# A change to a kernel

A Trainium2 kernel in Tile. Each change is traced through the code before it is run; then its result is given, and at the end why.

## The inputs

From the reference program:

~~~python
D_MODEL = 1024
BATCH = 1
SEQ = 512
DEPTH = 2
GRID_W = 64
CTX_LEN = 256
N_EVEN = (DEPTH + 1) // 2
N_ODD = DEPTH // 2
HEAD_DIM_A = 64
E_A = D_MODEL
HEADS_A = E_A // HEAD_DIM_A
E_B = D_MODEL
LORA_W = 64
LORA_A = 64
SHORT_CONV = 3
E_C = 2 * D_MODEL
CONF_CONV = 31
PROJ_EVEN = 4 * E_A + 4 * E_B
EVEN_SPLITS = [E_A, 2 * E_A, 3 * E_A, 4 * E_A, 4 * E_A + E_B, 4 * E_A + 2 * E_B, 4 * E_A + 3 * E_B]
RMS_EPS = 1e-6
LN_EPS = 1e-5
GN_EPS = 64e-5
kernel_name = "hybrid_rwkv7_shortconv_conformer_dit"
_drawn_inputs = setup_inputs
def setup_inputs(seed: int = 0) -> dict:
    key = jax.random.key(seed)
    ks = iter(jax.random.split(key, 40))
    nrm = lambda shape, s: jax.random.normal(next(ks), shape, jnp.float32) * s
    uni = lambda shape, lo, hi: jax.random.uniform(next(ks), shape, jnp.float32, lo, hi)
    D = D_MODEL
    return {
        "x": nrm((BATCH, SEQ, D), 1.0),
        "c": nrm((BATCH, D), 1.0),
        "ctx": nrm((BATCH, CTX_LEN, D), 1.0),
        "c_ctx": nrm((D,), 1.0),
        "mod_w": nrm((DEPTH, D, 3 * D), 0.5 * D ** -0.5),
        "mod_b": nrm((DEPTH, 3 * D), 0.01),
        "g_pre": 1.0 + nrm((DEPTH, D), 0.02),
        "g_post": 1.0 + nrm((DEPTH, D), 0.02),
        "ev_w_in": nrm((N_EVEN, D, PROJ_EVEN), D ** -0.5),
        "ev_w_out": nrm((N_EVEN, E_A + E_B, D), (E_A + E_B) ** -0.5),
        "ev_mu_rkv": uni((N_EVEN, 3, E_A), 0.0, 1.0),
        "ev_mu_wa": uni((N_EVEN, 2, D), 0.0, 1.0),
        "ev_w0": uni((N_EVEN, 2, E_A), -6.0, -0.5),
        "ev_w1": nrm((N_EVEN, 2, D, LORA_W), D ** -0.5),
        "ev_w2": nrm((N_EVEN, 2, LORA_W, E_A), 0.5 * LORA_W ** -0.5),
        "ev_a0": nrm((N_EVEN, 2, E_A), 0.1),
        "ev_a1": nrm((N_EVEN, 2, D, LORA_A), D ** -0.5),
        "ev_a2": nrm((N_EVEN, 2, LORA_A, E_A), 0.5 * LORA_A ** -0.5),
        "ev_k_k": 0.85 + nrm((N_EVEN, E_A), 0.05),
        "ev_k_a": 1.0 + nrm((N_EVEN, E_A), 0.05),
        "ev_r_k": nrm((N_EVEN, 2, HEADS_A, HEAD_DIM_A), 0.1),
        "ev_lnx_w": 1.0 + nrm((N_EVEN, E_A), 0.02),
        "ev_lnx_b": nrm((N_EVEN, E_A), 0.01),
        "ev_sc_w": nrm((N_EVEN, SHORT_CONV, E_B), SHORT_CONV ** -0.5),
        "od_w_in": nrm((N_ODD, D, 3 * E_C), D ** -0.5),
        "od_dw_w": nrm((N_ODD, CONF_CONV, E_C), CONF_CONV ** -0.5),
        "od_dw_b": nrm((N_ODD, E_C), 0.01),
        "od_ln_w": 1.0 + nrm((N_ODD, E_C), 0.02),
        "od_ln_b": nrm((N_ODD, E_C), 0.01),
        "od_w_out": nrm((N_ODD, E_C, D), E_C ** -0.5),
    }
def setup_inputs(seed=0):
    import zlib
    import numpy as np
    out = dict(_drawn_inputs(seed))
    spreads = {}
    factors = {'mod_b': 3.266,
     'g_pre': 3.867,
     'g_post': 6.965,
     'ev_mu_wa': 3.896,
     'ev_w1': 6.425,
     'ev_w2': 6.448,
     'ev_a0': 7.632,
     'ev_k_k': 22.088,
     'ev_k_a': 2.817,
     'ev_lnx_w': 200.0,
     'ev_lnx_b': 200.0,
     'od_dw_b': 8.0,
     'od_ln_w': 133.541,
     'od_ln_b': 200.0,
     'ctx': 3.237,
     'c_ctx': 7.036}
    for name, (base, spread) in spreads.items():
        noise = np.random.default_rng([zlib.crc32(name.encode()), seed]).standard_normal(out[name].shape)
        drawn = base * np.exp(spread * noise) if base else spread * noise
        out[name] = __import__('jax').numpy.asarray(drawn.astype(out[name].dtype))
    for name, factor in factors.items():
        out[name] = (out[name] * factor).astype(out[name].dtype)
    return out
~~~

## The kernel

This version passes the check below. Parts that the changes do not touch are left out, as marked.

~~~python
import math
from contextlib import ExitStack, nullcontext
import concourse.bass as bass
import concourse.tile as tile
from concourse import mybir
from concourse._compat import with_exitstack
F32 = mybir.dt.float32
F32R = mybir.dt.float32r
AF = mybir.ActivationFunctionType
ALU = mybir.AluOpType
PSUM = bass.MemoryType.PSUM
DRAM = bass.MemoryType.DRAM
P = 128
D = 1024
KT = 8
SEQ = 512
CTX = 256
TOK = CTX + SEQ
NPAIR = 8
CH = 64
NCTX = CTX // CH
NLAT = SEQ // CH
NCH = NCTX + NLAT
EC = 2048
NDFT = 79
NPROD = 119
LIGHT_AFTER = ((0, None, 0), (None, 1, 4))
HEAVY_AFTER = ((3, None, 3, 2), (5, None, None, None))
CONV_AFTER = (0, 2, 7, 6)
PA_ORDER = ((0, 1), (1, 0), (1, 1), (0, 0))
HEAVY = ("ANB", "ANBV")
STAGE = ("KLSMHVvF", "OPLSMHF", "OSPLMHFC")
FILL_R = (0, 0, 2, 3, 4, 4, 4, 4)
FILL_Z = (0, 1, 1, 1, 3, 3, 3, 3)
ZR = (slice(0, 64), slice(64, 128))
KAPPA = math.exp(-0.5)
RMS_EPS = 1e-6
LN_EPS = 1e-5
GN_EPS = 64e-5
COLS = ([("c", 8), ("c_ctx", 8)],
# ... lines 41 to 45 left out
def kernel_body(ctx: ExitStack, tc: tile.TileContext, I: dict, out: bass.AP):
    nc = tc.nc
    V, S, G, T = nc.vector, nc.scalar, nc.gpsimd, nc.tensor
    def mm(o, lhsT, rhs, start, stop):
        env["pe"] = T.matmul(o, lhsT, rhs, start=start, stop=stop)
        return env["pe"]
    def mm3(o, ah, al, bh, bl, start, stop, go=mm):
        go(o, ah, bh, start, False)
        go(o, ah, bl, False, False)
        go(o, al, bh, False, stop)
    cp = ctx.enter_context(tc.tile_pool(name="cp", bufs=1))
    dp = ctx.enter_context(tc.tile_pool(name="dp", bufs=1, space=DRAM))
    def const(name, shape, dt=F32):
        return cp.tile(shape, dt, tag=name, name=name)
    ident = const("ident", [P, P])
# ... lines 61 to 77 left out
    for gi, grp in enumerate(COLS):
        colt.append(const(f"cols{gi}", [P, sum(n for _, n in grp)]))
        off = 0
        for nm, n in grp:
            colpos[nm] = (gi, off, n)
            off += n
    def col(nm, j, n=1):
        gi, off, _ = colpos[nm]
        return colt[gi][:, off + j : off + j + n]
    s2 = const("s2", [P, KT, 2])
    modc0 = const("modc0", [P, 16, 2])
    gsc0 = const("gsc0", [P, 8, 2])
# ... lines 90 to 93 left out
    ysp = dp.tile([16, P, SEQ], F32, tag="ysp", name="ysp")
    psp = dp.tile([NPAIR, 4, P, SEQ], F32, tag="psp", name="psp")
    x1d = dp.tile([4, P, D], F32, tag="x1d", name="x1d")
    h0d = dp.tile([NPAIR, P, P], F32, tag="h0d", name="h0d")
    dwd = dp.tile([NPROD, EC], F32, tag="dwd", name="dwd")
    gvd = dp.tile([2, D], F32, tag="gvd", name="gvd")
    ps = ctx.enter_context(tc.tile_pool(name="ps", bufs=1, space=PSUM))
    w_in = I["ev_w_in"][0]
    wo = I["ev_w_out"][0]
    ORDER = list(range(8, 16)) + list(range(8))
    env = {"lo": V, "first": False}
    def bank(name, tag):
        return ps.tile([P, 512], F32, tag=tag, name=name, bufs=2 if tag in ("at", "zo") else 1)
    def hilo(src, raw, hi, lo, eng=nc.sync):
        if eng:
            eng.dma_start(raw if len(src.shape) == 2 else raw.rearrange("p (k c) -> p k c", c=src.shape[2]), src)
        else:
            raw = src
        S.copy(hi, raw)
        env["lo"].tensor_tensor(out=lo, in0=raw, in1=hi, op=ALU.subtract)
        return hi, lo
    def outproj(m0, tags, ks, held, early=lambda k: (None, None, None), between={}):
        acc = [[bank(f"o{m0 + m}{n}", tags[2 * m + n]) for n in range(2)] for m in range(2)]
        for k in ks:
            y, yr, ws = early(k)
            if y is None:
                y = op.tile([P, 512], F32R, tag="y", name=f"y{m0}_{k}", bufs=4)
# ... lines 121 to 123 left out
            else:
                if yr is None:
                    yr = op.tile([P, 256], F32, tag="yr", name=f"yr{m0}_{k}", bufs=4)
                hilo(ysp[k, :, m0 * P : m0 * P + 2 * P], yr, yh, yl)
            if k not in held:
                if ws is None:
                    ws = [op.tile([P, D], F32, tag="wr", name=f"wr{m0}_{k}", bufs=3)] + [
                        op.tile([P, D], F32R, tag="w", name=f"w{x}{m0}_{k}", bufs=6) for x in "hl"]
                held[k] = hilo(wo[k * P : (k + 1) * P, :], *ws)
            wh, wl = held[k]
            for m in range(2):
                ms = slice(m * P, (m + 1) * P)
                for n in range(2):
                    ns = slice(n * 512, n * 512 + 512)
                    mm3(acc[m][n], yh[:, ms], yl[:, ms], wh[:, ns], wl[:, ns], k == ks[0], k == ks[-1])
            if k in between:
                between[k]()
        return acc
    l0, rs = ExitStack(), ExitStack()
    flip = {"mm": 0, "at": 0}
    I32 = mybir.dt.int32
    RMAGIC = float(0x5F3759DF - (1 << 22) - (1 << 31))
    def ps_mm(name):
        flip["mm"] ^= 1
        return ps.tile([P, 512], F32, tag=f"mm{flip['mm']}", name=name)
    def ps_at(name):
        return ps.tile([P, 512], F32, tag="at", name=name, bufs=2)
    cvp = l0.enter_context(tc.tile_pool(name="cvp", bufs=1, reuse_waits="tile"))
    hlp = rs.enter_context(tc.tile_pool(name="hlp", bufs=1, reuse_waits="tile", side="right"))
    wp = rs.enter_context(tc.tile_pool(name="wp", bufs=2, reuse_waits="tile", side="right"))
    wk = l0.enter_context(tc.tile_pool(name="wk", bufs=1, reuse_waits="tile"))
    NBUF = {"tmp": 3, "bon": 3, "AR": 6, "BK": 2, "BKt": 4, "UV": 2, "E": 2, "PC0": 4, "PC1": 4, "rnq": 2,
            "H": 2}
    SIZE = {"AR": D, "BK": 1536, "BKt": D, "UV": 2 * D, "O": 768, "X": D, "E": 4 * D, "P": 528, "H": 256, "HP": 256,
            "h0": 256, "PC0": 8, "PC1": 8, "rnq": 48, "xtmp": 144}
    def w(tag, name, dt=F32):
        return wk.tile([P, SIZE.get(tag, 512)], dt, tag=tag, name=name, bufs=NBUF.get(tag, 1))
    def ch3(t, x=CH):
        return t.rearrange("p (c x) -> p c x", x=x)
    def small(name, shape):
        return cvp.tile(shape, F32, tag=name, name=name)
# ... lines 165 to 174 left out
    mwB = [cvp.tile([P, SEQ], F32, tag=f"{t}{z}", name=f"mwb{t}{z}") for t in ("tanhl", "xal") for z in range(2)]
    lorl = []
    hlat = tuple(hlp.tile([P, KT, SEQ], F32R, tag=t, name=t) for t in ("hlh", "hll"))
    hlp.tile([P, 8], F32, tag="pad", name="padh")
    E0 = w("E", "hctx", F32R).rearrange("p (a k c) -> p a k c", a=2, k=KT)
    hch, hcl = E0[:, 0], E0[:, 1]
    E1 = w("E", "ectx")
    G.memset(sg[:, :, 0:66:65], 0.0)
    uhs = [ps.tile([P, 512], F32, tag=f"uh{i}", name=f"uh{i}") for i in range(2)]
    half = {}
    def hc(nmh, j):
        return hcol[:, half[nmh] + j : half[nmh] + j + 1]
    def start():
        def rows(gi, eng):
            rw = w(("P", "kk", "kd", "a")[gi], f"rows{gi}")
            n_all = 0
            for nm, n in COLS[gi]:
                src = colsrc[nm]
                while len(src.shape) > 1:
                    src = src.rearrange("a b -> (a b)" if len(src.shape) == 2 else "a b c -> (a b c)")
                eng.dma_start(rw[n_all : n_all + n, 0:P], src.rearrange("(a b) -> a b", b=P))
                n_all += n
            return rw, n_all
        def turn(gi, rw, n_all):
            pt = ps_at(f"rowsT{gi}")
            T.transpose(pt[:, :n_all], rw[:n_all, 0:P], ident[:n_all, :n_all])
            V.tensor_copy(colt[gi], pt[:, :n_all])
        turn(0, *rows(0, nc.scalar))
        S.activation(s2[:, :, 0], col("c", 0, 8), AF.Silu)
        S.activation(s2[:, :, 1], col("c_ctx", 0, 8), AF.Silu)
        dft = w("xtmp", "dft")[:31, :NPROD]
        tokt = [w("AR", f"tok{j}") for j in range(6)]
        for j in range(6):
            nc.sync.dma_start(tokt[j], I["ctx"][0, j * P : (j + 1) * P, :] if j < 2 else
                              I["x"][0, (j - 2) * P : (j - 1) * P, :])
        uvt = [w("UV", f"uvt{k}") for k in range(2)]
        mws = [E1[:, D * q : D * q + D] for q in range(4)] + [w("X", "mw4"), uvt[1][:, D : 2 * D]]
        hp = [t[:, 0:D] for t in uvt] + [w(t, f"hp{k}")[:, 0:D] for k, t in enumerate(("BKt",) * 4 + ("BK",) * 2)]
        for j in range(6):
            rs = ss6[:, 8 + j : 9 + j]
            sq_ = S.activation(hp[7], tokt[j], AF.Square, accum_out=ss6[:, j : j + 1])
            S.activation(rs, ss6[:, j : j + 1], AF.Sqrt, bias=epsr[:, 0:1], scale=1.0 / D)
            V.reciprocal(rs, rs)
            V.tensor_scalar(out=tokt[j], in0=tokt[j], scalar1=rs, scalar2=None, op0=ALU.mult)
        nc.gpsimd.dma_start(dft, I["dft"])
        whs = []
        for n in range(4):
            ns = slice(n * 512, n * 512 + 512)
            dww = w("lwh", "dww3") if n == 3 else cvp.tile([P, SEQ], F32, tag=("cg", "yb", "gz")[n], name=f"dww{n}")
            nc.gpsimd.dma_start(dww[:31], I["od_dw_w"][0, :, ns])
            pw = ps_mm(f"pwh{n}")
            mm(pw[:NPROD], dft, dww[:31], True, True)
            wh = w(("k_", "v_", "r_", "lwl")[n], f"wh{n}")
            with tc.issue_after(sq_.ins):
                S.copy(wh[:NPROD], pw[:NPROD])
            whs.append((ns, wh))
        rws = [rows(gi, nc.gpsimd) for gi in (1, 2, 3)]
        for ns, wh in whs:
            nc.gpsimd.dma_start(dwd[0 : NPROD - 1, ns], wh[: NPROD - 1])
        nc.gpsimd.dma_start(dwd[NPROD - 1 : NPROD, :], I["od_dw_b"])
        mp = ps.tile([P, 512], F32, tag="zo", name="mp", bufs=2)
        V.memset(mp, 0.0)
        mps = []
        for kt in range(KT):
            mwk = []
            for b in range(2):
                mw = mws[(2 * kt + b) % 6]
                env["last"] = nc.sync.dma_start(mw, I["mod_w"][0, kt * P : (kt + 1) * P, b * D : b * D + D])
                mwk.append(mw)
            go = pinned()
            for q in (2, 3, 0, 1):
                mp_ = go(mp[32 * q : 32 * q + 2, :], s2[:, kt, :], mwk[q // 2][:, q % 2 * 512 : q % 2 * 512 + 512],
                         kt == 0, kt == KT - 1)
            mps.append(mp_.ins)
        with tc.issue_after(env["last"].ins):
            first_w["k0"] = load_w(8, "k0")
            first_w["k1"] = early_w(9, mws[1])
        with tc.issue_after(mps[4]):
            for gi in range(3):
                turn(gi + 1, *rws[gi])
        mrow = E1[:, 0:512]
        V.tensor_copy(mrow[:, 0:256], mp[:, 0:256])
        S.copy(mrow[:, 256:512], mp[:, 256:512])
        mt = ps_at("mt")
        for j in range(4):
            T.transpose(mt[:, j * P : (j + 1) * P], mrow[:, j * P : (j + 1) * P], ident)
        V.tensor_tensor(out=modc0.rearrange("p (q j) b -> p q j b", q=4),
                        in0=mt.rearrange("p (j q x) -> p q j x", j=4, q=4)[:, :, :, 0:2],
                        in1=col("mod_b0", 0, 16).rearrange("p (q j) -> p q j", q=4).unsqueeze(3).to_broadcast([P, 4, 4, 2]),
                        op=ALU.add)
        V.scalar_tensor_tensor(out=gsc0, in0=modc0[:, 8:16, :], scalar=1.0,
                               in1=col("g_pre0", 0, 8).unsqueeze(2).to_broadcast([P, 8, 2]),
                               op0=ALU.add, op1=ALU.mult)
        for kt in range(KT):
            for c0, cn in ((0, 1), (257, 2), (771, 1)):
                G.memset(hp[kt][:, c0 : c0 + cn], 0.0)
        for kt in range(KT):
            for (j0, nj, o0) in ((0, 2, 1), (2, 4, 259)):
                pt = ps_mm(f"xt{kt}_{j0}")
                with tc.issue_after(mps[min(kt + 2, KT - 1)]):
                    for j in range(nj):
                        T.transpose(pt[:, j * P : (j + 1) * P], tokt[j0 + j][:, kt * P : (kt + 1) * P], ident)
                S.copy(hp[kt][:, o0 : o0 + nj * P], pt[:, : nj * P])
        for (z, n, d0) in ((1, CTX, 1), (0, SEQ, 259)):
            for kt in range(KT):
                hv = hp[kt][:, d0 : d0 + n]
                dh_, dl_ = (hch, hcl) if z else hlat
                S.activation(dh_[:, kt, :], hv, AF.Identity, scale=gsc0[:, kt, z : z + 1], bias=modc0[:, kt, z : z + 1])
                if z == 0 and kt % 2:
                    S.activation(hv, hv, AF.Identity, scale=gsc0[:, kt, z : z + 1], bias=modc0[:, kt, z : z + 1])
                else:
                    V.tensor_scalar(out=hv, in0=hv, scalar1=gsc0[:, kt, z : z + 1],
                                    scalar2=modc0[:, kt, z : z + 1], op0=ALU.mult, op1=ALU.add)
                V.tensor_tensor(out=dl_[:, kt, :], in0=hv, in1=dh_[:, kt, :], op=ALU.subtract)
        V.tensor_scalar(out=omu, in0=col("mu_rkv", 0, 24), scalar1=-1.0, scalar2=1.0, op0=ALU.mult, op1=ALU.add)
        V.tensor_scalar(out=hmu, in0=col("mu_rkv", 0, 24), scalar1=0.5, scalar2=None, op0=ALU.mult)
        V.tensor_scalar(out=owa, in0=col("mu_wa", 0, 16), scalar1=-1.0, scalar2=1.0, op0=ALU.mult, op1=ALU.add)
        V.tensor_scalar(out=hwa, in0=col("mu_wa", 0, 16), scalar1=0.5, scalar2=None, op0=ALU.mult)
        V.tensor_scalar(out=hka, in0=col("k_a", 0, 8), scalar1=0.5, scalar2=None, op0=ALU.mult)
        V.tensor_scalar(out=oka, in0=hka, scalar1=-1.0, scalar2=1.0, op0=ALU.mult, op1=ALU.add)
        ho = 0
        for nmh, nh in (("w0", 16), ("a0", 16), ("lnx_w", 8), ("lnx_b", 8), ("sc_w", 24)):
            V.tensor_scalar(out=hcol[:, ho : ho + nh], in0=col(nmh, 0, nh), scalar1=0.5, scalar2=None, op0=ALU.mult)
            half[nmh] = ho
            ho += nh
        return hp
    def start_w1():
        w1 = []
        for x, tags in (("w", ("tmp", "tmp")), ("a", ("tmp", "r_"))):
            w1.append([w(t, f"{x}1{b}").rearrange("p (k z r) -> p k z r", k=4, z=2) for b, t in enumerate(tags)])
            for b in range(2):
                for z in range(2):
                    nc.sync.dma_start(w1[-1][b][:, :, z, :],
                                        I[f"ev_{x}1"][0, z, 512 * b : 512 * b + 512].rearrange("(k p) r -> p k r", p=P))
        nc.sync.dma_start(blk, I["blk"])
        nc.sync.dma_start(ctr, I["ctr"])
        nc.sync.dma_start(maskE, I["maskE"])
        nc.sync.dma_start(scm, I["scm"])
        return w1
    def lora(hp, w1, between):
        pwl, pal = (ps.tile([P, 512], F32, tag="zo", name=n, bufs=2) for n in ("pwl", "pal"))
        pwc = ps_at("pwc")
        for kt in range(KT):
            h1 = hp[kt][:, 1:771]
            dh = w("AR", f"dh{kt}")[:, 0:770]
            V.tensor_tensor(out=dh, in0=hp[kt][:, 0:770], in1=hp[kt][:, 2:772], op=ALU.add)
            for (zi, pl) in ((0, pwl), (1, pal)):
                xw = E1[:, (2 * kt + zi) % 4 * D : (2 * kt + zi) % 4 * D + 770]
                S.activation(xw, h1, AF.Copy, scale=owa[:, zi * 8 + kt : zi * 8 + kt + 1])
                V.scalar_tensor_tensor(out=xw, in0=dh, scalar=hwa[:, zi * 8 + kt : zi * 8 + kt + 1], in1=xw,
                                       op0=ALU.mult, op1=ALU.add)
                lhs = w1[zi][kt // 4][:, kt % 4].rearrange("p a b -> p (a b)")
                mm(pl, lhs, xw[:, 258:770], kt == 0, kt == KT - 1)
                mm(pwc[:, zi * CTX : (zi + 1) * CTX], lhs, xw[:, 0:CTX], kt == 0 and zi == 0, kt == KT - 1 and zi == 1)
            if kt % 2:
                between()
        lorl.extend([cvp.tile([P, SEQ], F32R, tag=f"{t}{z}", name=f"{t}{z}") for z in range(2)] for t in ("tanhl", "xal"))
        S.activation(lorc[0], pwc[:, 0:CTX], AF.Tanh)
        S.copy(lorc[1], pwc[:, CTX : 2 * CTX])
        for i, pl in enumerate((pwl, pal)):
            t, th = w("tmp", f"lor{i}"), w("tmp", f"lorh{i}", F32R)
            S.activation(t, pl, AF.Copy if i else AF.Tanh)
            S.copy(th, t)
            for z in range(2):
                rows, hr, lr = (slice(64 * x, 64 * x + 64) for x in (z, i, 1 - i))
                S.copy(lorl[i][z][hr], th[rows])
                V.tensor_tensor(out=lorl[i][z][lr], in0=t[rows], in1=th[rows], op=ALU.subtract)
    def lo_for(nm):
        env["lo"] = V
    def w_half(src, name):
        raw = wp.tile([P, 512], F32, tag="wr", name="wr" + name, bufs=2)
        hi, lo = (wp.tile([P, 512], F32R, tag="w" + x, name=f"w{x}{name}", bufs=3) for x in "hl")
        with tc.high_priority() if env["first"] else nullcontext():
            return hilo(src, raw, hi, lo)
    def early_w(cb, raw):
        res = []
        for b in range(2):
            t = w("AR", f"wk1{b}", F32R)
            src = w_in[512 * b : 512 * b + 512, cb * P : (cb + 1) * P].rearrange("(k p) c -> p k c", p=P)
            res.append(hilo(src, raw[:, 512 * b : 512 * b + 512], t[:, 0:512], t[:, 512:1024]))
        return res
    def load_w(cb, name):
        lo_for(name)
        src = w_in[:, cb * P : (cb + 1) * P].rearrange("(k p) c -> p k c", p=P)
        return [w_half(src[:, 4 * b : 4 * b + 4, :], f"{name}{b}") for b in range(2)]
    def proj(wt, o, h):
        for kt in range(KT):
            ks = slice(kt % 4 * P, kt % 4 * P + P)
            wh, wl = wt[kt // 4]
            mm3(o, wh[:, ks], wl[:, ks], h[0][:, kt, :], h[1][:, kt, :], kt == 0, kt == KT - 1)
    def shifted(pl, res, p, which):
        j, n = which * 8 + p, pl.shape[1]
        S.activation(res, pl, AF.Copy, scale=omu[:, j : j + 1])
        V.scalar_tensor_tensor(out=res[:, 1:n], in0=pl[:, 0 : n - 1], scalar=hmu[:, j : j + 1],
                               in1=res[:, 1:n], op0=ALU.mult, op1=ALU.add)
        V.scalar_tensor_tensor(out=res[:, 0 : n - 1], in0=pl[:, 1:n], scalar=hmu[:, j : j + 1],
                               in1=res[:, 0 : n - 1], op0=ALU.mult, op1=ALU.add)
    def project(p, which, rc=None, between=None):
# ... lines 373 to 384 left out
        rl = cvp.tile([P, SEQ], F32, tag=tag, name="l" + nm)
        shifted(pl, rl, p, which)
        nc.gpsimd.dma_start(psp[p, which], rl)
    def state(lat, x):
        ps_ = [x] if lat else [2 * x, 2 * x + 1]
        m = SEQ // len(ps_)
        return {"lat": lat, "nm": ("l" if lat else "c") + str(x), "p": x,
                "parts": [(p, slice(j * m, (j + 1) * m)) for j, p in enumerate(ps_)]}
    def prep_ctx(b, between=None, st=None, kinds=(1, 2), inner=None):
        st = st or state(False, b)
        for which in kinds:
            st["rkv"[which]] = t = w("rkv"[which] + "_", "rkv"[which] + st["nm"])
            for p, cs in st["parts"]:
                project(p, which, t[:, cs], inner)
                if between:
                    between()
        return st
    def prep_lat(p):
        st = state(True, p)
        st["H"] = w("h0", f"h0_{p}")[:, 0:P].rearrange("p (z x) -> p z x", z=2)
        for which in (1, 2, 0):
            t = w("rkv"[which] + "_", "rkv"[which] + st["nm"])
            nc.gpsimd.dma_start(t, psp[p, which])
            st["rkv"[which]] = t
        nc.gpsimd.dma_start(st["H"], h0d[p].rearrange("p (z x) -> p z x", z=2))
        return st
    def anchored(st, i):
        es = ExitStack()
        if st is not None and i is not None:
            for x in st["anc"][min(i, len(st["anc"]) - 1)]:
                es.enter_context(tc.issue_after(x))
        return es
    def rsqrt(y, hx, u):
        V.tensor_scalar(out=y.bitcast(I32), in0=hx.bitcast(I32), scalar1=-0.5, scalar2=RMAGIC, op0=ALU.mult, op1=ALU.add)
        for _ in range(3):
            V.tensor_tensor(out=u, in0=y, in1=y, op=ALU.mult)
            V.tensor_tensor(out=u, in0=u, in1=hx, op=ALU.mult)
            V.scalar_tensor_tensor(out=y, in0=u, scalar=1.5, in1=y, op0=ALU.subtract, op1=ALU.mult)
    def light(st, an=None):
        la = LIGHT_AFTER[an is not None and an["lat"]]
        with anchored(an, la[0]):
            light0(st)
        for z in range(2):
            with anchored(an, la[z + 1]):
                lightz(st, z)
    def light0(st):
        lat, nm, parts = st["lat"], st["nm"], st["parts"]
        k_, r_ = st["k"], st.get("r")
# ... lines 433 to 449 left out
        def low_(i, z, name):
            pl = ps_at(name)
            if lat:
                mm(pl, lwh[:, i, z, :], lorl[i][z], True, False)
                mm(pl, lwl[:, i, z, :], lorl[i][z], False, True)
            else:
                rows = slice(64 * z, 64 * z + 64)
                for lw, (_, cs) in zip(lws, parts):
                    mm(pl[:, cs], lw[rows, i, :], lorc[i][rows, :], True, True)
            return pl
# ... lines 460 to 466 left out
        rw = w("rnq", "rnq" + nm)
        rq, hx, ru = (rw[:, 16 * i : 16 * i + 16] for i in range(3))
        V.tensor_scalar(out=hx, in0=ct.rearrange("p (a b) -> p a b", b=32)[:, :, 0], scalar1=1e-24, scalar2=0.5,
                        op0=ALU.max, op1=ALU.mult)
# ... lines 471 to 473 left out
        kk = w("kk", "kk" + nm)
# ... lines 475 to 481 left out
    bufs = {}
    def buf(tag, st, z=0):
        key = (tag, st["lat"], st["p"] % 2, z)
        if key not in bufs:
            if tag == "E" and not st["lat"]:
                t = E1[:, st["p"] % 2 * 2 * D : st["p"] % 2 * 2 * D + 2 * D]
            else:
                t = w(tag, "%s%d%d%d" % key)
            bufs[key] = t.rearrange("p (h q x) -> p h q x", h=2, q=16) if tag == "E" else ch3(t, P)
        return bufs[key]
    def lightz(st, z):
        lat, nm, parts, low, kk = (st[x] for x in ("lat", "nm", "parts", "low", "kk"))
        k_, r_, bon = st["k"], st.get("r"), st.get("bon")
# ... lines 495 to 511 left out
        S.activation(cumf, cumf, AF.Exp, scale=-0.5 * KAPPA)
        PC = w(f"PC{z}", f"PC{nm}{z}")
        S.copy(PC, cum[:, :, 64])
        st["PC"].append(PC)
        kd = w("kd", f"kd{nm}{z}")
        for p, cs in parts:
            S.activation(kd[:, cs], a[:, cs], AF.Identity, scale=hka[:, p : p + 1], bias=oka[:, p : p + 1])
        V.tensor_tensor(out=kd, in0=kd, in1=k_, op=ALU.mult)
# ... lines 520 to 527 left out
        V.scalar_tensor_tensor(out=a, in0=a, scalar=1.0, in1=kk, op0=ALU.add, op1=ALU.mult)
        AR = ch3(w("AR", f"AR{nm}{z}"), P)
        BK = ch3(w("BK", f"BK{nm}{z}"), 3 * CH)
# ... lines 531 to 542 left out
        V.scalar_tensor_tensor(out=BK[:, :, ZR[1]], in0=ba, scalar=0.5, in1=iPr, op0=ALU.mult, op1=ALU.mult)
        V.tensor_tensor(out=BK[:, :, ZR[0]], in0=kdc, in1=iPr[:, :, ::-1] if z else iPr, op=ALU.mult)
# ... lines 545 to 547 left out
    def pinned(behind=()):
        prev = []
        def go(o, lhsT, rhs, start=True, stop=True, op=mm):
            e = op(o, lhsT, rhs, start, stop)
            if not prev:
                for x in behind:
                    tc.add_manual_dep(e.ins, x.ins.name,
                                      mybir.DependencyInfo(mybir.DependencyClass.Sync, mybir.DependencyReason.DATA),
                                      reason="both banks free")
            if prev:
                tc.add_manual_dep(e.ins, prev[-1].name,
                                  mybir.DependencyInfo(mybir.DependencyClass.NoSync, mybir.DependencyReason.DATA),
                                  reason="written order")
            prev[:] = [e.ins]
            return e
        return go
    def tr(o, a, idn, start, stop):
        return T.transpose(o, a, idn)
    def kb(BK, h, c):
        return BK[ZR[h], c, h * CH : h * CH + P]
    def heavy(st, an=None):
        ha = (None,) * 4 if an is None else HEAVY_AFTER[an["lat"]]
        lat, nm = st["lat"], st["nm"]
        UV = buf("UV", st)
        E = buf("E", st)
        st["UV"], st["E"], st["BKt"] = UV, E, [buf("BKt", st, z) for z in range(2)]
        def pa():
            for gi, (z, g) in enumerate(PA_ORDER if lat else ((0, 0), (1, 0))):
                with anchored(an, ha[gi if lat else 2 * gi]):
                    AR, BK = st["AR"][z], st["BK"][z]
# ... lines 578 to 589 left out
        def pb():
            for z in range(2):
                pbs = [ch3(ps_at(f"pb{nm}{z}{h}")) for h in range(2)]
                go = pinned(st["ev"] if lat else ())
                st["ev"] = []
                for c in range(NLAT):
                    for h in (1, 0):
                        go(pbs[h][:, c, :], kb(st["BK"][z], h, c), ident[ZR[h], ZR[h]], op=tr)
                for h in range(2):
                    st["ev"].append(S.copy(st["BKt"][z][:, :, ZR[h]], pbs[h]))
        def nt():
            for h in range(2):
                for b in range(2):
                    rs = slice(64 * (1 - h) + 32 * b, 64 * (1 - h) + 32 * b + 32)
                    S.copy(Nt[rs], E[rs, h, :, 32 * b : 32 * b + 32])
        def pv():
            pv, v_ = ch3(ps_at(f"pv{nm}")), st["v"]
            for c in range(NLAT):
                for h in range(2):
                    mm(pv[ZR[h], c, :], v_[ZR[h], c * CH : (c + 1) * CH], ctr[ZR[h], ZR[h]], True, True)
            for z in range(2):
                for h in range(2):
                    src = pv[ZR[h]].rearrange("p (j c) x -> p j c x", j=2)
                    dst = UV[ZR[h], z * NLAT : (z + 1) * NLAT, ZR[h]].rearrange("p (j c) x -> p j c x", j=2)
                    S.copy(dst, src if lat or not z else src[:, :, ::-1, :])
        def po():
            if lat:
                bon = st["bon"]
                pb = ps_at("pbon" + nm)
                mm(pb, blk, bon, True, True)
                V.scalar_tensor_tensor(out=bon, in0=pb, scalar=0.5, in1=st["v"], op0=ALU.mult, op1=ALU.mult)
# ... lines 621 to 623 left out
    def solve(st):
        nm, E = st["nm"], st["E"]
        Xt = w("X", "X" + nm)
        X = Xt.rearrange("p (a b) -> p a b", b=32)
        Yt = w("Y", "Y" + nm)
        Y = Yt.rearrange("p (a b) -> p a b", b=16)
# ... lines 630 to 642 left out
        nm, E, Y = st["nm"], st["E"], st["Y"]
# ... lines 644 to 665 left out
    def chain_ctx(st, i):
        UV, E, BKt, AR, PC = (st[x] for x in ("UV", "E", "BKt", "AR", "PC"))
        nm, b, uh, H = st["nm"], st["p"], uhs[0], st.get("H")
        def four(t):
            return t[:, 0:256].rearrange("p (k x) -> p k x", x=CH)
        Hn = four(w("H", f"H{nm}_{i}"))
        st["H"] = Hn
        zo = ps.tile([P, 512], F32, tag="zo", name=f"zo{nm}_{i}", bufs=2)
# ... lines 674 to 689 left out
        def pc(k, i):
            return PC[k // 2][:, 4 * (1 - k % 2 if k // 2 else k % 2) + i :][:, 0:1]
# ... lines 692 to 705 left out
    def scale_H(st, H, i):
        t = w("HP", f"HP{st['nm']}_{i}")[:, 0:P].rearrange("p (z x) -> p z x", z=2)
        for z in range(2):
            S.activation(t[:, z, :], H[:, z, :], AF.Copy, scale=st["PC"][z][:, i : i + 1])
        return t
    def chain_lat(st, i):
        nm, p = st["nm"], st["p"]
        UV, E, BKt, AR, PC = st["UV"], st["E"], st["BKt"], st["AR"], st["PC"]
# ... lines 714 to 717 left out
        H, HP = st["H"], st["HP"]
        cs = (i, nch - 1 - i)
        O = st["O"]
        zo = ps.tile([P, 4, CH], F32, tag="zo", name=f"zo{nm}_{i}", bufs=2)
# ... lines 722 to 757 left out
    def gate(p, cb, nm):
        wt = load_w(cb + p, f"{nm}{p}")
        pz = ps_mm(f"p{nm}{p}")
        proj(wt, pz, hlat)
        g = cvp.tile([P, SEQ], F32, tag="gz", name=f"g{nm}{p}")
        S.activation(g, pz, AF.Tanh, scale=0.5)
        V.scalar_tensor_tensor(out=g, in0=g, scalar=1.0, in1=pz, op0=ALU.add, op1=ALU.mult)
        return g
    def finish(st):
# ... lines 767 to 769 left out
        rw = wk.tile([P, 32], F32, tag="orq", name=f"orq{p}")
        S.activation(ch3(sq), O3, AF.Square)
        V.tensor_reduce(rw[:, 0:8], ch3(sq), mybir.AxisListType.X, ALU.add)
        V.tensor_scalar(out=rw[:, 0:8], in0=rw[:, 0:8], scalar1=0.5 / CH, scalar2=0.5 * GN_EPS, op0=ALU.mult, op1=ALU.add)
        rsqrt(rw[:, 8:16], rw[:, 0:8], rw[:, 16:24])
        V.tensor_tensor(out=O3, in0=O3, in1=rw[:, 8:16].unsqueeze(2).to_broadcast([P, 8, CH]), op=ALU.mult)
        po = ps.tile([P, 512], F32, tag="zo", name=f"po{p}", bufs=2)
        go = pinned()
# ... lines 778 to 783 left out
        V.scalar_tensor_tensor(out=oT, in0=po, scalar=hc("lnx_w", p), in1=oT, op0=ALU.mult, op1=ALU.add)
        V.scalar_tensor_tensor(out=oT, in0=oT, scalar=hc("lnx_b", p), in1=gz, op0=ALU.add, op1=ALU.mult)
        nc.gpsimd.dma_start(ysp[p], oT)
    def fill(p):
        project(p, 0)
        gz = gate(p, 24, "za")
        nc.gpsimd.dma_start(psp[p, 3], gz)
    def after(anchor):
        return tc.issue_after(anchor) if anchor is not None else nullcontext()
    def conv_branch(p, an=None):
# ... lines 794 to 798 left out
        cg = cvp.tile([P, SEQ], F32, tag="cg", name=f"cg{p}")
# ... lines 800 to 804 left out
        V.tensor_tensor(out=cx[:, :, 1:65], in0=ch3(pxb), in1=ch3(cg), op=ALU.mult)
        yb = cvp.tile([P, SEQ], F32, tag="yb", name=f"yb{p}")
# ... lines 807 to 814 left out
        V.tensor_tensor(out=yb, in0=pbg, in1=yb, op=ALU.mult)
        with after(anchors[3]):
            gz = gate(p, 56, "zb")
        V.tensor_tensor(out=yb, in0=yb, in1=gz, op=ALU.mult)
        nc.gpsimd.dma_start(ysp[8 + p], yb)
    first_w = {}
    hp = start()
# ... lines 822 to 824 left out
    lorc = [lorc_[:, 0:CTX], lorc_[:, CTX : 2 * CTX]]
    mws = [w(t, f"mwr{i}")[:, 0:512] for i, t in enumerate(("O", "lwh", "bon", "bon"))]
    mv = {"n": 0}
    def home(g, q):
        if g % 2:
            return mws[q]
        return mwB[q] if g < 8 else E1[:, 2 * D + 512 * q : 2 * D + 512 * q + 512]
    def rest():
        n = mv["n"]
        mv["n"] += 1
        if n:
            g = n - 1
            half_, kt = g // 8, g % 8
            if kt == 0:
                mv["acc"] = uhs[0] if half_ == 0 else ps.tile([P, 512], F32, tag="zo", name="mpb", bufs=2)
                V.memset(mv["acc"], 0.0)
            go = pinned()
            qs = (3, 2, 1, 0) if g % 2 else (0, 1, 2, 3)
            with tc.issue_after(env["pe"].ins):
                for q in qs:
                    with tc.high_priority() if q != qs[0] else nullcontext():
                        go(mv["acc"][32 * q : 32 * q + 2, :], s2[:, kt, :], home(g, q), kt == 0, kt == KT - 1)
            if kt == KT - 1:
                rested(half_, mv["acc"])
        for g in ((n + 1,) if n else (0, 1)):
            for q in ((0, 1, 2, 3), (3, 2, 1, 0))[g % 2] if g < 16 else ():
                u = 4 * (g // 8) + q
                layer, c0 = (0, 2 * D + 512 * u) if u < 2 else (1, 512 * (u - 2))
                src = I["mod_w"][layer, g % 8 * P : (g % 8 + 1) * P, c0 : c0 + 512]
                if g < 2:
                    with tc.issue_after(env["last"].ins):
                        nc.sync.dma_start(home(g, q), src)
                else:
                    nc.gpsimd.dma_start(home(g, q), src)
    def rested(half_, acc):
        row = w("HP", f"mrow{half_}")
        mt = ps_at(f"mr{half_}")
        for b in range(2):
            S.copy(row, acc[:, 256 * b : 256 * b + 256])
            for j in range(2):
                T.transpose(mt[:, (2 * b + j) * P : (2 * b + j + 1) * P], row[:, j * P : (j + 1) * P], ident)
        src = mt.rearrange("p (j q x) -> p q j x", j=4, q=4)[:, :, :, 0]
        for dst, u0, n, bias in (((gate0, 0, 2, col("mod_b0", 16, 8)), (modc1[:, 0:8], 2, 2, col("mod_b1", 0, 8)))
                                 if half_ == 0 else ((modc1[:, 8:24], 0, 4, col("mod_b1", 8, 16)),)):
            V.tensor_tensor(out=dst.rearrange("p (q j) -> p q j", q=n), in0=src[:, u0 : u0 + n],
                            in1=bias.rearrange("p (q j) -> p q j", q=n), op=ALU.add)
        if half_ == 0:
            V.memset(acc, 0.0)
    def fills(x):
        for p in range(8):
            if FILL_R[p] == x:
                project(p, 0)
            if FILL_Z[p] == x:
                gz = gate(p, 24, "za")
                nc.gpsimd.dma_start(psp[p, 3], gz)
    sts = [prep_ctx(0, rest)]
    lora(*first, rest)
    env["first"] = True
    light(sts[0])
    sts.append(prep_ctx(1, rest, kinds=(1,), inner=rest))
    heavy(sts[0])
    sts[0]["pv"]()
# ... lines 887 to 894 left out
    for s in range(12):
# ... lines 896 to 902 left out
        if s == 11:
            finish(st)
            break
        env["first"] = s < 4
        for x in STAGE[(s >= 2) + (s >= 4)]:
            if x == "S":
# ... lines 909 to 914 left out
            elif x == "K":
                sts.append(prep_ctx(s + 2, kinds=(1,)))
            elif x == "V":
                prep_ctx(s + 2, st=sts[s + 2], kinds=(2,))
            elif x == "v":
                sts[s + 2]["pv"]()
            elif x == "P" and s < 10:
                sts.append(prep_lat(s - 2))
            elif x == "L" and s < 10:
                light(sts[s + 2], st)
            elif x == "H" and s < 10:
                heavy(sts[s + 2], st)
            elif x == "F":
# ... lines 928 to 930 left out
            elif x == "C":
                conv_branch(s - 3, st["anchor"])
                if s == 10:
                    rs.close()
                    op = rs.enter_context(tc.tile_pool(name="op", bufs=1, reuse_waits="tile", side="right"))
# ... lines 936 to 950 left out
    held = {}
# ... lines 952 to 971 left out
    op.tile([P, 8], F32, tag="pad", name="pado")
    l0.close()
    with ExitStack() as l1:
        lp = l1.enter_context(tc.tile_pool(name="lp", bufs=1, reuse_waits="tile"))
        BUFS = {"wz": 4, "wa": 10, "wb": 10, "pt": 2, "xr": 8, "a": 4, "pr": 4, "raw": 3}
        def lt(tag, name, dt=F32):
            return (lq if tag in ("xr", "pr") else lp).tile([P, 512 if tag in ("a", "pr") else D], dt, tag=tag, name=name,
                                                            bufs=BUFS[tag])
        def split(src, name, tag):
            raw = lt("raw", name + "r")
            return hilo(src, raw, *(lt(tag, name + x, F32R) for x in "hl"))
        def big(name, shape, dt=F32):
            return lp.tile(shape, dt, tag=name, name=name)
        def dense(name):
            flip["mm"] = (flip["mm"] + 1) % 4
            return bank(name, ("mm0", "mm1", "uh0", "uh1")[flip["mm"]])
        def rstd(ssq, eps):
            r_ = S.activation(ssq[:, 2:3], ssq[:, 2:3], AF.Sqrt, bias=epsr[:, eps : eps + 1], scale=1.0 / D)
            V.reciprocal(ssq[:, 3:4], ssq[:, 2:3])
            return r_
        def gate_rows(layer):
            g = lq.tile([P, D], F32, tag="gg", name="gg1") if layer else lt("wz", "gg0")
            nc.gpsimd.dma_start(g, gvd[layer].unsqueeze(0).to_broadcast([P, D]))
            return g
        def post(m, pss, gg):
            xr = lt("wz", f"x{m}")
            nc.gpsimd.dma_start(xr, I["x"][0, m * P : (m + 1) * P, :])
            ssq = lp.tile([P, 4], F32, tag="ssq", name=f"ssqa{m}", bufs=4)
            t = lp.tile([P, D], F32, tag="pt", name=f"pta{m}", bufs=2)
# ... lines 1001 to 1011 left out
        def norm(m, x1):
            ssq = lp.tile([P, 4], F32, tag="ssq", name=f"ssqb{m}", bufs=4)
            xn = lp.tile([P, D], F32, tag="pt", name=f"xn{m}", bufs=2)
# ... lines 1015 to 1043 left out
        V.tensor_tensor(out=dfl, in0=dfw, in1=dfh, op=ALU.subtract)
        nc.gpsimd.dma_start(dbe, I["dbe"])
        nc.gpsimd.dma_start(dinv, I["dinv"])
        def rows(m):
            norm(m, post(m, acc0[m], gg))
        order2 = ORDER[-3:] + ORDER[:-3]
# ... lines 1050 to 1056 left out
            def forward():
                px = [bank(f"px{n}{m}{s}", "zo") for s in range(2)]
                for s in range(2):
                    tp(px[s][:NPROD], dfh, ahl[s], True, False)
                for s in range(2):
                    tp(px[s][:NPROD], dfl, ahl[s], False, True)
                for s in range(2):
                    V.scalar_tensor_tensor(out=pr[s][:NPROD], in0=px[s][:NPROD], scalar=dbe[:, 0:1],
                                           in1=What[:, n * 512 : n * 512 + 512], op0=ALU.add, op1=ALU.mult)
            def back():
                pc = bank(f"pc{n}{m}", "at")
                for b in range(2):
                    bs = slice(256 * b, 256 * b + 256)
                    for s in range(2):
                        tp(pc[64 * s : 64 * s + 64, bs], dinv, pr[s][:NPROD, bs])
                cr = cres[m][n // 2][:, (n % 2) * 512 : (n % 2) * 512 + 512]
                S.copy(cr, pc)
                V.bn_stats(stats[:, m, n, :], cr)
# ... lines 1075 to 1078 left out
        def weights(n):
            for part, tag in ((1, "wa"), (0, "wb")):
                for kt in range(0, KT, 2):
                    c0 = part * EC + n * 512
                    src = w1_in[kt * P : (kt + 2) * P, c0 : c0 + 512].rearrange("(a p) c -> p a c", p=P)
                    w = split(src, f"wc{n}{part}{kt}", tag)
                    for q in range(2):
                        ws[part, kt + q] = [t[:, q * 512 : q * 512 + 512] for t in w]
        def products(n, m):
            ms = slice(m * P, (m + 1) * P)
            pp = []
            for part in (1, 0):
                pu = dense(f"pu{n}{m}{part}")
                for kt in range(KT):
                    wh, wl = ws[part, kt]
                    mm3(pu, h1h[:, kt, ms], h1l[:, kt, ms], wh, wl, kt == 0, kt == KT - 1, mm if n + m < 2 else tp)
                pp.append(pu)
                if late:
                    late.pop(0)()
            return pp
        def gated(n, m, pp):
            a = lt("a", f"a{n}{m}")
            S.activation(a, pp[0], AF.Sigmoid)
            V.tensor_tensor(out=a, in0=pp[1], in1=a, op=ALU.mult)
            ah = lt("wz", f"ah{n}{m}", F32R)
            ahl = [ah[:, 512 * s : 512 * s + 512] for s in range(2)]
            for s in range(2):
                hr, lr = slice(64 * s, 64 * s + 64), slice(64 - 64 * s, 128 - 64 * s)
                S.copy(ahl[s][hr], a[hr])
                V.tensor_tensor(out=ahl[s][lr], in0=a[hr], in1=ahl[s][hr], op=ALU.subtract)
            return ahl
# ... lines 1110 to 1118 left out
        lq = rs.enter_context(tc.tile_pool(name="lq", bufs=1, reuse_waits="tile", side="right"))
        What = lq.tile([NPROD, EC], F32, tag="What", name="What")
# ... lines 1121 to 1131 left out
        for m in range(4):
            mv = lp.tile([P, 4], F32, tag="mv", name=f"mv{m}", bufs=2)
# ... lines 1134 to 1168 left out
        lq.tile([P, 8], F32, tag="pad", name="padq")
# ... lines 1170 to 1172 left out
        ssqs = [lp.tile([P, 4], F32, tag="ssq", name=f"ssqc{m}", bufs=4) for m in range(4)]
        svs = [lp.tile([P, 2, 512], F32, tag="pt", name=f"sv{q}", bufs=2) for q in range(2)]
        KEEP = 4
        for n in range(2):
            sl = slice(n * 512, n * 512 + 512)
            acc = [dense(f"f{n}{m}") if n == 0 else bank(f"f{n}{m}", ("at", "zo")[m // 2]) for m in range(4)]
            wf = {}
            def go(j, m):
                yh, yl = ys[j]
                ms = slice(m * P, (m + 1) * P)
                wh, wl = (t[:, (j % 2) * 512 : (j % 2) * 512 + 512] for t in wf[j // 2])
                mm3(acc[m], yh[:, ms], yl[:, ms], wh, wl, j == 0, j == 15)
# ... lines 1185 to 1211 left out
def _consts():
    import numpy as np
    f = np.float32
    ident = np.eye(P, dtype=f)
# ... lines 1216 to 1221 left out
    for h in range(2):
        k, b = (slice(64 * x, 64 * x + 64) for x in (h, 1 - h))
        m[:, h, 0, :64] = np.tile(i < j, (2, 1))
        m[:, h, 0, 64:] = np.tile(i <= j, (2, 1))
# ... lines 1226 to 1244 left out
        gr, gi = np.cos(th * (15 - q)), -np.sin(th * (15 - q))
# ... lines 1246 to 1259 left out
_INS = ["x", "c", "ctx", "c_ctx", "mod_w", "mod_b", "g_pre", "g_post", "ev_w_in", "ev_w_out", "ev_mu_rkv",
        "ev_mu_wa", "ev_w0", "ev_w1", "ev_w2", "ev_a0", "ev_a1", "ev_a2", "ev_k_k", "ev_k_a", "ev_r_k",
        "ev_lnx_w", "ev_lnx_b", "ev_sc_w", "od_w_in", "od_dw_w", "od_dw_b", "od_ln_w", "od_ln_b", "od_w_out"]
def kernel(**inputs):
# ... lines 1264 to 1272 left out
    for name, a in every.items():
        a = _np.ascontiguousarray(a)
        arrays[f"in_{name}_dram"] = a
        aps[name] = nc.dram_tensor(f"in_{name}_dram", a.shape, _mybir.dt.from_np(a.dtype), kind="ExternalInput").ap()
    out = nc.dram_tensor("out_0_dram", (1, SEQ, D), F32, kind="ExternalOutput").ap()
# ... lines 1278 to 1282 left out
~~~

## The check

Each version is built for the chip and then run in the instruction-level simulator with its race detector on. The run must end, and the outputs must be finite and agree with the reference within bounds. A version can fail by a data race, a semaphore race, a deadlock, NaN or inf, wrong values, a read of memory that it has not written, or a refusal by the build. The simulator fills memory that was never written with NaN and refuses most reads of bytes that still belong to an earlier tile. Tile gives a tile its slot at its first write; tiles of one tag take their slots in the order in which the code first writes them, while other ready work may be reordered; a deadlock over slots is found when the kernel is built. The race detector takes semaphore waits and drains, with what follows from them, as order. Queue order serves between TensorE's matmuls and transposes, except in the row-tile case below; on another engine it does not order a compute instruction's write after an earlier compute instruction's read, whatever the distance. It also counts as data races, when nothing orders them, two engines on one PSUM bank and 32-partition quadrant, reads included; two matmuls from different row tiles of one tiling mode into one bank and quadrant; and two Pool instructions in which different Q7 cores both read or both write the same 16 partitions, the cores being counted from each operand's start partition. A wait on an engine's compute instruction covers its earlier compute instructions. Most reads of SBUF or PSUM bytes last written under another tensor's name are refused, padding included.

## Change 1, to the kernel above

~~~diff
--- before.py
+++ after.py
@@ -186,7 +186,7 @@
         return hcol[:, half[nmh] + j : half[nmh] + j + 1]
     def start():
         def rows(gi, eng):
-            rw = w(("P", "kk", "kd", "a")[gi], f"rows{gi}")
+            rw = w(("P", "k_", "v_", "r_")[gi], f"rows{gi}")
             n_all = 0
             for nm, n in COLS[gi]:
                 src = colsrc[nm]
@@ -222,70 +222,79 @@
             ns = slice(n * 512, n * 512 + 512)
             dww = w("lwh", "dww3") if n == 3 else cvp.tile([P, SEQ], F32, tag=("cg", "yb", "gz")[n], name=f"dww{n}")
             nc.gpsimd.dma_start(dww[:31], I["od_dw_w"][0, :, ns])
-            pw = ps_mm(f"pwh{n}")
+            pw = ps_mm(f"pwh{n}") if n % 2 else uhs[n // 2]
             mm(pw[:NPROD], dft, dww[:31], True, True)
-            wh = w(("k_", "v_", "r_", "lwl")[n], f"wh{n}")
+            wh = w(("kk", "kd", "a", "lwl")[n], f"wh{n}")
             with tc.issue_after(sq_.ins):
                 S.copy(wh[:NPROD], pw[:NPROD])
             whs.append((ns, wh))
         rws = [rows(gi, nc.gpsimd) for gi in (1, 2, 3)]
-        for ns, wh in whs:
-            nc.gpsimd.dma_start(dwd[0 : NPROD - 1, ns], wh[: NPROD - 1])
-        nc.gpsimd.dma_start(dwd[NPROD - 1 : NPROD, :], I["od_dw_b"])
-        mp = ps.tile([P, 512], F32, tag="zo", name="mp", bufs=2)
-        V.memset(mp, 0.0)
-        mps = []
-        for kt in range(KT):
-            mwk = []
-            for b in range(2):
-                mw = mws[(2 * kt + b) % 6]
-                env["last"] = nc.sync.dma_start(mw, I["mod_w"][0, kt * P : (kt + 1) * P, b * D : b * D + D])
-                mwk.append(mw)
-            go = pinned()
-            for q in (2, 3, 0, 1):
-                mp_ = go(mp[32 * q : 32 * q + 2, :], s2[:, kt, :], mwk[q // 2][:, q % 2 * 512 : q % 2 * 512 + 512],
-                         kt == 0, kt == KT - 1)
-            mps.append(mp_.ins)
-        with tc.issue_after(env["last"].ins):
-            first_w["k0"] = load_w(8, "k0")
-            first_w["k1"] = early_w(9, mws[1])
-        with tc.issue_after(mps[4]):
-            for gi in range(3):
-                turn(gi + 1, *rws[gi])
-        mrow = E1[:, 0:512]
-        V.tensor_copy(mrow[:, 0:256], mp[:, 0:256])
-        S.copy(mrow[:, 256:512], mp[:, 256:512])
-        mt = ps_at("mt")
-        for j in range(4):
-            T.transpose(mt[:, j * P : (j + 1) * P], mrow[:, j * P : (j + 1) * P], ident)
-        V.tensor_tensor(out=modc0.rearrange("p (q j) b -> p q j b", q=4),
-                        in0=mt.rearrange("p (j q x) -> p q j x", j=4, q=4)[:, :, :, 0:2],
-                        in1=col("mod_b0", 0, 16).rearrange("p (q j) -> p q j", q=4).unsqueeze(3).to_broadcast([P, 4, 4, 2]),
-                        op=ALU.add)
-        V.scalar_tensor_tensor(out=gsc0, in0=modc0[:, 8:16, :], scalar=1.0,
-                               in1=col("g_pre0", 0, 8).unsqueeze(2).to_broadcast([P, 8, 2]),
-                               op0=ALU.add, op1=ALU.mult)
+        first_w["spectra"] = whs
+        mods = I["mod_w"][0, :, 0 : 2 * D].rearrange("p (s a c) -> p s a c", s=2, a=2)
+        def mod_half(a, at):
+            mp = ps.tile([P, 512], F32, tag="zo", name=f"mp{a}", bufs=2)
+            V.memset(mp[0:64], 0.0)
+            mps = []
+            for kt in range(KT):
+                mw = mws[(at + kt) % 6].rearrange("p (s c) -> p s c", s=2)
+                env["last"] = nc.sync.dma_start(mw, mods[kt * P : (kt + 1) * P, :, a])
+                go = pinned()
+                for q in range(2):
+                    mp_ = go(mp[32 * q : 32 * q + 2, :], s2[:, kt, :], mw[:, q], kt == 0, kt == KT - 1)
+                mps.append(mp_.ins)
+            return mp, mps
+        def mod_cols(a, mp):
+            mrow = w("bon", f"mrow{a}")[0:64]
+            V.tensor_copy(mrow[:, 0:256], mp[0:64, 0:256])
+            S.copy(mrow[:, 256:512], mp[0:64, 256:512])
+            mt = ps.tile([P, 512], F32, tag="zo", name=f"mt{a}", bufs=2)
+            for j in range(4):
+                T.transpose(mt[:, j * 64 : (j + 1) * 64], mrow[:, j * P : (j + 1) * P], ident[0:64, 0:64])
+            sl = slice(4 * a, 4 * a + 4)
+            V.tensor_tensor(out=modc0.rearrange("p (s k) b -> p s k b", s=2)[:, :, sl],
+                            in0=mt[:, 0:256].rearrange("p (j s x) -> p s j x", j=4, s=2)[:, :, :, 0:2],
+                            in1=col("mod_b0", 0, 16).rearrange("p (s k) -> p s k", s=2)[:, :, sl].unsqueeze(3)
+                            .to_broadcast([P, 2, 4, 2]), op=ALU.add)
+            V.scalar_tensor_tensor(out=gsc0[:, sl], in0=modc0[:, 8 + 4 * a : 12 + 4 * a, :], scalar=1.0,
+                                   in1=col("g_pre0", 4 * a, 4).unsqueeze(2).to_broadcast([P, 4, 2]),
+                                   op0=ALU.add, op1=ALU.mult)
+        def turned(a, mps):
+            for kt in range(4 * a, 4 * a + 4):
+                for i, (j0, nj, o0) in enumerate(((0, 2, 1), (2, 4, 259))):
+                    pt = uhs[i]
+                    with tc.issue_after(mps[min(kt + 1, KT - 1)]):
+                        for j in range(nj):
+                            T.transpose(pt[:, j * P : (j + 1) * P], tokt[j0 + j][:, kt * P : (kt + 1) * P], ident)
+                    (V.tensor_copy if i else S.copy)(hp[kt][:, o0 : o0 + nj * P], pt[:, : nj * P])
+        def made(a):
+            for kt in range(4 * a, 4 * a + 4):
+                for (z, n, d0) in ((1, CTX, 1), (0, SEQ, 259)):
+                    hv = hp[kt][:, d0 : d0 + n]
+                    dh_, dl_ = (hch, hcl) if z else hlat
+                    S.activation(dh_[:, kt, :], hv, AF.Identity, scale=gsc0[:, kt, z : z + 1], bias=modc0[:, kt, z : z + 1])
+                    if z == 0 and kt % 2:
+                        S.activation(hv, hv, AF.Identity, scale=gsc0[:, kt, z : z + 1], bias=modc0[:, kt, z : z + 1])
+                    else:
+                        V.tensor_scalar(out=hv, in0=hv, scalar1=gsc0[:, kt, z : z + 1],
+                                        scalar2=modc0[:, kt, z : z + 1], op0=ALU.mult, op1=ALU.add)
+                    V.tensor_tensor(out=dl_[:, kt, :], in0=hv, in1=dh_[:, kt, :], op=ALU.subtract)
         for kt in range(KT):
             for c0, cn in ((0, 1), (257, 2), (771, 1)):
                 G.memset(hp[kt][:, c0 : c0 + cn], 0.0)
-        for kt in range(KT):
-            for (j0, nj, o0) in ((0, 2, 1), (2, 4, 259)):
-                pt = ps_mm(f"xt{kt}_{j0}")
-                with tc.issue_after(mps[min(kt + 2, KT - 1)]):
-                    for j in range(nj):
-                        T.transpose(pt[:, j * P : (j + 1) * P], tokt[j0 + j][:, kt * P : (kt + 1) * P], ident)
-                S.copy(hp[kt][:, o0 : o0 + nj * P], pt[:, : nj * P])
-        for (z, n, d0) in ((1, CTX, 1), (0, SEQ, 259)):
-            for kt in range(KT):
-                hv = hp[kt][:, d0 : d0 + n]
-                dh_, dl_ = (hch, hcl) if z else hlat
-                S.activation(dh_[:, kt, :], hv, AF.Identity, scale=gsc0[:, kt, z : z + 1], bias=modc0[:, kt, z : z + 1])
-                if z == 0 and kt % 2:
-                    S.activation(hv, hv, AF.Identity, scale=gsc0[:, kt, z : z + 1], bias=modc0[:, kt, z : z + 1])
-                else:
-                    V.tensor_scalar(out=hv, in0=hv, scalar1=gsc0[:, kt, z : z + 1],
-                                    scalar2=modc0[:, kt, z : z + 1], op0=ALU.mult, op1=ALU.add)
-                V.tensor_tensor(out=dl_[:, kt, :], in0=hv, in1=dh_[:, kt, :], op=ALU.subtract)
+        mp, mps = mod_half(0, 0)
+        with tc.issue_after(mps[2]):
+            for gi in range(3):
+                turn(gi + 1, *rws[gi])
+        mod_cols(0, mp)
+        turned(0, mps)
+        turned(1, mps)
+        with tc.issue_after(env["last"].ins):
+            first_w["k0"] = load_w(8, "k0")
+            first_w["k1"] = early_w(9, mws[2])
+        mp, mps = mod_half(1, 3)
+        made(0)
+        mod_cols(1, mp)
+        made(1)
         V.tensor_scalar(out=omu, in0=col("mu_rkv", 0, 24), scalar1=-1.0, scalar2=1.0, op0=ALU.mult, op1=ALU.add)
         V.tensor_scalar(out=hmu, in0=col("mu_rkv", 0, 24), scalar1=0.5, scalar2=None, op0=ALU.mult)
         V.tensor_scalar(out=owa, in0=col("mu_wa", 0, 16), scalar1=-1.0, scalar2=1.0, op0=ALU.mult, op1=ALU.add)
@@ -878,6 +887,9 @@
                 gz = gate(p, 24, "za")
                 nc.gpsimd.dma_start(psp[p, 3], gz)
     sts = [prep_ctx(0, rest)]
+    for ns, wh in first_w["spectra"]:
+        nc.gpsimd.dma_start(dwd[0 : NPROD - 1, ns], wh[: NPROD - 1])
+    nc.gpsimd.dma_start(dwd[NPROD - 1 : NPROD, :], I["od_dw_b"])
     lora(*first, rest)
     env["first"] = True
     light(sts[0])
~~~

### Trace

1. The diff, in order.
 - `rows`: the landing tags become P, k_, v_, r_ instead of P, kk, kd, a.
 - `pw`: products 0 and 2 go to `uhs[0]` and `uhs[1]`; 1 and 3 stay on `ps_mm`. `wh` moves to tags kk, kd, a, lwl.
 - The `dwd` stores leave `start` and go behind `prep_ctx(0, rest)`, through `first_w["spectra"]`.
 - The modulation is cut into halves `a`: two-row-group `mp` (tag zo), `mrow` in tag bon, `mt` in zo, 64-wide transposes, half writes of `modc0` and `gsc0`.
 - `turned` transposes tokens through `uhs`; `made` forms hi and lo in two halves.
 - `early_w` takes `mws[2]` instead of `mws[1]`.

2. Row tags. Does a slot wait cycle arise? rows1..3 take k_, v_, r_ and are last read by `turn(gi + 1, ...)`, inside `start`. Next on r_ is `start_w1`'s `a1` tile; next on k_ and v_ are `prep_ctx`'s. All come after the turns in code, and the turns need only the row DMAs, `ident`, `mps[2]` and a PSUM bank of tag at, which only earlier turns hold. The wait runs one way.

3. Spectra tiles. `wh0..2` and `wh3` hold kk, kd, a, lwl until the moved stores. The next printed owners of kk and kd are `kk{nm}` and `kd{nm}`, and the next tile of tag a is used in `lightz`, all under `light(sts[0])`, which comes after the stores. The lwl owner and the lines between `hp = start()` and `lorc` are left out. A store needs only its `wh`, written by `S.copy(wh[:NPROD], ...)`, so it can run without any later owner. Rows 0..117 of `dwd` come from `wh[:118]`, row 118 from `od_dw_b`: the same bytes as before, and `dwd` is read only in the second layer.

4. PSUM for the products. n=0 uses `uhs[0]`, n=1 mm1, n=2 `uhs[1]`, n=3 mm0. The old code toggled `flip["mm"]` 4+16=20 times and the new code 2 times, so parity is unchanged. Each `mm` has start and stop true, so the Trainium skill's first-matmul flag makes old bits irrelevant. The tiles `uhs` were created just before `start`, hence the bytes stay under one tensor name.

5. Weight slices, by hand. `mods` splits 2048 columns as s·1024 + a·512 + c. `mods[rows, :, a]` is [128, 2, 512]; `mw` is [128, 2, 512] from 1024 columns. Shapes agree for all six places, X (1024) and the `uvt[1]` upper half included. Half 0 uses places 0,1,2,3,4,5,0,1; half 1 with `at`=3 uses 3,4,5,0,1,2,3,4. Does `early_w` in place 2 collide? Half 0 last read place 2 at kt=2, and half 1 refills it at kt=5, after the raw copy's readers in code order. These are tracked overwrites on tiles E1, X and uvt, so the semaphores are generated.

6. `mp` contents. `V.memset(mp[0:64], 0.0)`; matmuls write partitions 0,1 and 32,33 with start at kt=0. The two quadrants clear separately, so the groups do not disturb each other. The reads are `mp[0:64, 0:256]` on VectorE and `mp[0:64, 256:512]` on ScalarE: rows 2..31 and 34..63 are zeros, hence finite. Could the two readers collide on the bank? Tile's bank tracker orders a pair of engines in one bank of one tensor.

7. `mrow` and `mt`. `w("bon", ...)[0:64]` has all 512 columns written before the transposes. Transpose input is [64, 128], identity [64, 64], output [128, 64] at j·64; the last ends at column 256. Every operand begins at partition 0, so only row tile 0 is involved. Column j·64 + 32·s + x holds tile j of section s, input x. The view `(j s x) -> p s j x` takes x 0:2. Destination index is s·8 + 4a + j. For s=1, a=1, j=3 that is 15, the weight columns 1024+512+384=1920, which is 15·128. The bias view has the same order and broadcasts to [P,2,4,2]. `gsc0[:, 4a:4a+4]` reads `modc0[:, 8+4a:12+4a]`. Numbers agree at both ends.

8. zo rotation: mp0, mt0, mp1, mt1, then pwl, pal, over two slots. mp1 needs mp0 released, which happens after mrow0's copies; mt1 needs mt0's V read. No later tile is needed by an earlier one. bon has 3 slots: mrow0, mrow1, `mwr2`, then `mwr3` in mrow0's slot after its transposes. No cycle there either, and no tag grows in size.

9. `col("mod_b0")` and `col("g_pre0")`: who writes them first? `turn(gi + 1, ...)` for all groups stands before `mod_cols(0, mp)` in code, so both reads see written columns. `mps[2]` exists then, with eight entries.

10. `turned`. At kt=0, `uhs[0]` receives 2 blocks, columns 0..255, copied by ScalarE to `hp[0][:, 1:257]`; `uhs[1]` receives 4 blocks, copied by VectorE to 259..770. kt=1 rewrites the same banks. Is the rewrite ordered behind the copies? Same tile, same bytes, so the tracked overwrite waits on the copy. kt=7 waits on `mps[7]`, capped by `min`. Pads 0, 257, 258 and 771 come from the Pool memsets, disjoint from these columns; hp[7]'s earlier Square output is rewritten through tracked accesses.

11. AR: six slots, all tokens. `early_w`'s `wk10`, `wk11` need two of the slots held by the tokens, which takes all eight kt of `turned`. Both `turned` calls depend on half 0 only and precede `early_w`. Half 1's place 2 waits for the raw readers, which wait for those tokens: a straight chain, with no return edge.

12. `made(0)` reads `gsc0` and `modc0` at kt 0..3, written by `mod_cols(0)`; `made(1)` reads 4..7, after `mod_cols(1)`. kt=3: shift index 3, scale index 11, both from half 0. Each `hv` is read by ScalarE before its in-place rewrite, as the old body did it; the loop nesting alone is exchanged, and iterations touch disjoint columns. `env["last"]` ends as half 1's last load, valid for `rest`.

13. `uhs` afterwards. `rest` memsets `uhs[0]` and starts at kt=0. Initialisation and use of `uhs[1]` fall partly in left-out lines; whatever initialises it stands after `start` in code, since creation is immediately before it, so leftover transposes are not what it first sees if it is initialised there.

14. Weighing. No fault is found in the printed lines. The riskiest new access is the repeated rewrite of `uhs[0]` and `uhs[1]` with two different evacuating engines, closed by tracked overwrite on one tile, `pt = uhs[i]`. Second is the long hold of kk, kd, a and lwl, closed by the stores placed before `light(sts[0])`. The forecast is a pass, with the remaining doubt in the left-out users of lwl and `uhs[1]`.

Verdict before the run: it passes the check (chance of passing: 84 in 100).

### Result

The version passed the check.

## Why change 1 passed

A near version deadlocked:

~~~text
DeadlockException: Deadlock detected!
Tile Yc1_2374 (needed by I-2376, InstDMACopy from kernel.py::640) is waiting for a slot of tag 'Y' of pool 'wk' (bufs=1); all of that tag's slots are held by Yc0_1313.
Tile wk10_335 (needed by I-337, InstTensorCopy from kernel.py::112) is waiting for a slot of tag 'AR' of pool 'wk' (bufs=6); all of that tag's slots are held by tok0_134, tok1_135, tok2_136, tok3_137, tok4_138, tok5_139.
Tile pcv0_638 (needed by I-639, InstMatmult from kernel.py::50) is waiting for a slot of tag 'mm1' of pool 'ps' (bufs=1); all of that tag's slots are held by plk0_520.
[cut]
~~~

From that version to this one:

~~~diff
--- before.py
+++ after.py
@@ -263,8 +263,8 @@
                 for i, (j0, nj, o0) in enumerate(((0, 2, 1), (2, 4, 259))):
                     pt = uhs[i]
-                    with tc.issue_after(mps[min(2 * (kt % 4) + 2, KT - 1)]):
+                    with tc.issue_after(mps[min(kt + 1, KT - 1)]):
                         for j in range(nj):
                             T.transpose(pt[:, j * P : (j + 1) * P], tokt[j0 + j][:, kt * P : (kt + 1) * P], ident)
-                    S.copy(hp[kt][:, o0 : o0 + nj * P], pt[:, : nj * P])
+                    (V.tensor_copy if i else S.copy)(hp[kt][:, o0 : o0 + nj * P], pt[:, : nj * P])
         def made(a):
             for kt in range(4 * a, 4 * a + 4):
@@ -288,4 +288,5 @@
         mod_cols(0, mp)
         turned(0, mps)
+        turned(1, mps)
         with tc.issue_after(env["last"].ins):
             first_w["k0"] = load_w(8, "k0")
@@ -293,5 +294,4 @@
         mp, mps = mod_half(1, 3)
         made(0)
-        turned(1, mps)
         mod_cols(1, mp)
         made(1)
~~~

The tightest place is the AR tag: six slots, all filled by tok0 to tok5, while `early_w(9, mws[2])` needs two of them for its wk10 and wk11 halves. A slot comes free only when the last token transposes in `turned(1, ...)` have run. Meanwhile `mod_half(1, 3)` refills place 2 at kt=5, since (3+5)%6=2, so that load must wait for `early_w`'s readers of the raw weights.

Here `turned(1, mps)` stands before `mp, mps = mod_half(1, 3)`, so its anchors are half 0's matmuls. Tokens are released, wk10 is written, place 2 is read and then refilled: one direction.

In the near version `turned(1, mps)` came after the rebinding, so `mps` was half 1's. Its kt=6 and kt=7 transposes were anchored on mps[6] and mps[7]. Those follow half 1's kt=5 matmuls, which need place 2, which waits on `early_w`, which waits on the tokens: a ring. The message shows wk10 waiting for an AR slot with all six held by tok0 to tok5. The place 2 edge is not named there; it follows from the code. The Y and mm1 waits are likely downstream.

The deciding rule, that a tile gets its slot at first write once an earlier tile is released, comes from the check's text and the message.

The trace in hindsight. The forecast was right. Step 11 decided it, with step 5: all six AR slots hold tokens, `early_w` needs all eight kt of `turned`, and both calls "depend on half 0 only"; half 1's refill of place 2 at kt=5 recounts correctly. One detail of step 8 is false: `rest` loads its g=1 pieces in the order (3, 2, 1, 0), so `mwr3` is first written before `mwr2`, and the two take their bon slots the other way round; both still come after mrow0 and mrow1, so no cycle follows. The other steps hold. Step 14 ranked the `uhs` rewrites as riskiest, while the near version's run shows the AR chain was the place that breaks. Steps 3 and 13 rested on left-out lines for lwl and `uhs[1]`; the pass settles both doubts for the check, not for a chip run (not run).

To carry over. When an early weight load shares a landing place with a later stream and its destination tag is full, follow the chain from slot to last reader to that reader's `issue_after` anchor, and check which rebinding of the anchor list is in force at the call.
